# A change to a kernel

A Trainium2 kernel in Tile. Each change is traced through the code before it is run; then its result is given, and at the end why.

## The inputs

From the reference program:

~~~python
D_MODEL = 2048
BATCH = 1
SEQ = 256
DEPTH = 1
HEAD_DIM = 128
MLA_HEADS = D_MODEL // (2 * HEAD_DIM)
MOBA_HEADS = D_MODEL // (2 * HEAD_DIM)
MLA_NOPE = 128
MLA_ROPE = 64
MLA_V = 128
KV_RANK = 512
MOBA_BLOCK = 256
MOBA_TOPK = 3
Q_CHUNK = 128
MOBA_Q_CHUNK = 64
PLE_DIM = 256
ROPE_THETA = 10000.0
EPS = 1e-6
NEG = -1e30
D_FF = -(-8 * D_MODEL // (3 * 256)) * 256
MLA_Q_COLS = MLA_HEADS * (MLA_NOPE + MLA_ROPE)
MOBA_W = MOBA_HEADS * HEAD_DIM
MLA_OUT = MLA_HEADS * MLA_V
MIX_WIDTH = MLA_OUT + MOBA_W
IN_COLS = MLA_Q_COLS + KV_RANK + MLA_ROPE + 3 * MOBA_W
kernel_name = "hybrid_mla_moba_parallel_heads"
_drawn_inputs = setup_inputs
def setup_inputs(seed: int = 0) -> dict:
    key = jax.random.key(seed)
    ks = jax.random.split(key, 20)
    f32 = jnp.float32
    def w(k, shape, fan_in):
        return jax.random.normal(k, shape, f32) * (fan_in ** -0.5)
    def gain(k, shape):
        return 1.0 + 0.02 * jax.random.normal(k, shape, f32)
    x = jax.random.normal(ks[0], (BATCH, SEQ, D_MODEL), f32)
    p = jax.random.normal(ks[1], (DEPTH, BATCH, SEQ, PLE_DIM), f32)
    positions = jnp.broadcast_to(jnp.arange(SEQ, dtype=jnp.int32)[None, :], (BATCH, SEQ))
    return {
        "x": x,
        "p": p,
        "positions": positions,
        "attn_norm": gain(ks[2], (DEPTH, D_MODEL)),
        "w_in": w(ks[3], (DEPTH, D_MODEL, IN_COLS), D_MODEL),
        "kv_norm": gain(ks[4], (DEPTH, KV_RANK)),
        "w_ukv": w(ks[5], (DEPTH, KV_RANK, MLA_HEADS * (MLA_NOPE + MLA_V)), KV_RANK),
        "w_o": w(ks[6], (DEPTH, MIX_WIDTH, D_MODEL), MIX_WIDTH),
        "ffn_norm": gain(ks[7], (DEPTH, D_MODEL)),
        "w_gate": w(ks[8], (DEPTH, D_MODEL, D_FF), D_MODEL),
        "w_up": w(ks[9], (DEPTH, D_MODEL, D_FF), D_MODEL),
        "w_down": w(ks[10], (DEPTH, D_FF, D_MODEL), D_FF),
        "ple_norm": gain(ks[11], (DEPTH, D_MODEL)),
        "w_ple_gate": w(ks[12], (DEPTH, D_MODEL, D_MODEL), D_MODEL),
        "w_ple_proj": w(ks[13], (DEPTH, PLE_DIM, D_MODEL), PLE_DIM),
        "final_norm": gain(ks[14], (D_MODEL,)),
    }
def setup_inputs(seed=0):
    import zlib
    import numpy as np
    out = dict(_drawn_inputs(seed))
    spreads = {}
    factors = {'attn_norm': 8.0, 'kv_norm': 8.0, 'ffn_norm': 4.21, 'ple_norm': 8.0, 'final_norm': 2.786}
    for name, (base, spread) in spreads.items():
        noise = np.random.default_rng([zlib.crc32(name.encode()), seed]).standard_normal(out[name].shape)
        drawn = base * np.exp(spread * noise) if base else spread * noise
        out[name] = __import__('jax').numpy.asarray(drawn.astype(out[name].dtype))
    for name, factor in factors.items():
        out[name] = (out[name] * factor).astype(out[name].dtype)
    return out
~~~

## The kernel

This version passes the check below. Parts that the changes do not touch are left out, as marked.

~~~python
from contextlib import ExitStack
import concourse.bass as bass
import concourse.tile as tile
from concourse import mybir
from concourse._compat import with_exitstack
F32 = mybir.dt.float32
F32R = mybir.dt.float32r
BF = mybir.dt.bfloat16
I32 = mybir.dt.int32
AF = mybir.ActivationFunctionType
ALU = mybir.AluOpType
AX = mybir.AxisListType
PSUM = bass.MemoryType.PSUM
SEQ, D = 256, 2048
NT = SEQ // 128
KD = D // 128
HM, HB = 8, 8
NOPE, ROPE, DH = 128, 64, 128
RANK, PLE, DFF = 512, 256, 5632
C_KV = HM * (NOPE + ROPE)
C_PE = C_KV + RANK
C_QB = C_PE + ROPE
C_KB = C_QB + HB * DH
C_VB = C_KB + HB * DH
EPS = 1e-6
NEG = -1e30
MAGIC = 12582912.0
TWO_PI = 6.283185307179586
@with_exitstack
def kernel_body(ctx, tc, x, p, positions, attn_norm, w_in, kv_norm, w_ukv, w_o, ffn_norm,
                             w_gate, w_up, w_down, ple_norm, w_ple_gate, w_ple_proj, final_norm,
                             inv_freq, out):
    nc = tc.nc
    ctx.enter_context(tc.manual_schedule())
    const = ctx.enter_context(tc.tile_pool(name="const", bufs=1))
    wpool = ctx.enter_context(tc.tile_pool(name="wpool", bufs=3))
    big = ctx.enter_context(tc.tile_pool(name="big", bufs=1))
    work = ctx.enter_context(tc.tile_pool(name="work", bufs=2))
    small = ctx.enter_context(tc.tile_pool(name="small", bufs=2))
    psum = ctx.enter_context(tc.tile_pool(name="psum", bufs=1, space=PSUM))
    bank = [psum.tile([128, 512], F32, name=f"bank{i}") for i in range(8)]
    B = {"acc": bank[0:4], "rot": bank[4:8], "next": 0}
    def obank():
        b = B["rot"][B["next"] % len(B["rot"])]
        B["next"] += 1
        return b
    def swap_banks():
        n, rot = B["next"] % len(B["rot"]), B["rot"]
        B["acc"], B["rot"], B["next"] = rot[n:] + rot[:n], B["acc"], 0
    aT = [big.tile([128, KD, SEQ], F32R, name=f"aT{i}") for i in range(2)]
    xt = big.tile([128, NT, D], F32, name="x", tag="xh")
    x_v = x.rearrange("b (t q) d -> q (b t) d", q=128)
    def load_x(dst, c0, c1):
        nc.sync.dma_start(dst[:, :, c0:c1], x_v[:, :, c0:c1])
    jp = const.tile([128, 128], I32, name="jp")
    nc.gpsimd.iota(jp, pattern=[[1, 128]], base=0, channel_multiplier=-1)
    tabs = big.tile([128, 1152], F32, name="tabs", tag="tabs")
    cos, sin = (tabs[:, i:i + 128].rearrange("q (t f) -> q t f", t=NT) for i in (0, 128))
    kpeT, mask, inv, growa, growb = tabs[:, 256:512], tabs[:, 512:896], tabs[:, 896:960], tabs[0:16, 1024:1152], tabs[0:36, 1024:1152]
    nc.sync.dma_start(growa, attn_norm.rearrange("o (k q) -> (o k) q", q=128))
    load_x(xt, 0, 256)
    posi = const.tile([128, NT], I32, name="posi")
    def load_small():
        nc.gpsimd.tensor_copy(inv[:, 0:1], xt[:, 0, 256:257])
        nc.gpsimd.dma_start(inv, bass.AP(tensor=inv_freq.tensor, offset=inv_freq.offset, ap=[[0, 128], [1, 64]]))
        nc.gpsimd.dma_start(posi, positions.rearrange("o (t q) -> q (o t)", q=128))
        for g, r0, n in ((kv_norm, 0, 4), (ffn_norm, 4, 16), (ple_norm, 20, 16)):
            nc.gpsimd.dma_start(growb[r0:r0 + n], g.rearrange("o (k q) -> (o k) q", q=128))
    warm = const.tile([128, 1], F32, name="warm0")
    nc.vector.memset(warm, 0.0)
    nc.scalar.copy(warm, warm)
    ident = const.tile([128, 128], F32, name="ident")
    nc.vector.tensor_scalar(ident, jp, 0.0, None, op0=ALU.is_equal)
    nc.vector.memset(mask[:, 128:256], 0.0)
    nc.vector.tensor_scalar(mask[:, 0:128], jp, 0.0, NEG, op0=ALU.is_gt, op1=ALU.mult)
    nc.vector.tensor_scalar(mask[:, 256:384], jp, 0.0, NEG, op0=ALU.is_gt, op1=ALU.mult)
    gain = const.tile([128, 52], F32, name="gain")
    def gains(rows, c0):
        n = rows.shape[0]
        b = obank()
        nc.tensor.transpose(b[:, 0:n], rows, ident[:n, :n])
        nc.vector.tensor_copy(gain[:, c0:c0 + n], b[:, 0:n])
    zero = work.tile([128, 512], BF, name="junk", tag="junk")
    nc.vector.memset(zero, 0.0)
    def warm_up(n):
        wb = obank()
        for _ in range(n):
            nc.tensor.matmul(wb, zero[:, 0:128], zero, start=True, stop=True)
    warm_up(4)
    gains(growa, 0)
    G_ATT, G_KV, G_FFN, G_PLE = 0, 16, 20, 36
    def split_psum(hi, lo, ps, scale=None):
        if scale is None:
            nc.scalar.copy(hi, ps)
            nc.vector.tensor_tensor(lo, ps, hi.bitcast(F32), op=ALU.subtract)
        else:
            nc.scalar.mul(hi, ps, scale)
            nc.vector.scalar_tensor_tensor(lo, ps, scale, hi.bitcast(F32), op0=ALU.mult, op1=ALU.subtract)
    def act_transpose(src, k0, g0, dst, kd0=None, scaled=False, sums=None):
        kd0 = k0 if kd0 is None else kd0
        part = src[:, :, k0 * 128:k0 * 128 + 256]
        if scaled:
            part = S["nrm"][:, (k0 // 2) % 2]
        b = obank()
        for i in range(2):
# ... lines 106 to 108 left out
        if sums is None:
            for i in range(2):
                split_psum(dst[0][:, kd0 + i, :], dst[1][:, kd0 + i, :], b[:, i * 256:(i + 1) * 256],
                           gain[:, g0 + k0 + i:g0 + k0 + i + 1])
            return
        whole, some = S["nrm"][:, 2], S["nrm"][:, 3]
        for i in range(2):
            nc.scalar.mul(whole[:, i], b[:, i * 256:(i + 1) * 256], gain[:, g0 + k0 + i:g0 + k0 + i + 1])
        split_psum(dst[0][:, kd0:kd0 + 2, :], dst[1][:, kd0:kd0 + 2, :], whole)
        a11, a21, a12, a22 = (whole[:, i, t * 128:(t + 1) * 128] for i in range(2) for t in range(2))
        some = some.rearrange("q a (b c) -> q (a b) c", b=2)[:, 0:3]
# ... lines 120 to 125 left out
    def square_sum(src, acc):
        junk = work.tile([128, 512], BF, name="junk", tag="junk")
        nc.scalar.activation(junk[:, :src.shape[-1]], src, AF.Square, accum_out=acc)
    def make_rstd(ss, n, name):
        nt = ss.shape[1]
        v = small.tile([128, nt], F32, name="rs_v", tag="rs_v")
        nc.vector.tensor_reduce(v, ss, axis=AX.X, op=ALU.add)
        nc.vector.tensor_scalar(v, v, 1.0 / n, EPS, op0=ALU.mult, op1=ALU.add)
        s = small.tile([128, nt], F32, name="rs_s", tag="rs_s")
        nc.scalar.activation(s, v, AF.Sqrt)
        y = small.tile([128, nt], F32, name="rs_y", tag="rs_y")
        nc.vector.reciprocal(y, s)
        e = small.tile([128, nt], F32, name="rs_e", tag="rs_e")
# ... lines 139 to 141 left out
        r = const.tile([128, nt], F32, name=name)
        nc.vector.tensor_tensor(r, y, e, op=ALU.mult)
        return r
    units = []
    class Unit:
        pass
    def group(name, srcs, ks, chunks, lhs, evac, pool=None, singles=0, per=2, sums=None, sevens=(), adding=(),
              order=None, swap=False, bank0=0, deep=False):
        pairs = [ks[i:i + 1] for i in range(singles)] + [ks[i:i + per] for i in range(singles, len(ks), per)]
        st = {"banks": None, "begun": set()}
        for i, pr in enumerate(pairs):
            u = Unit()
            u.name, u.srcs, u.ks, u.chunks, u.lhs, u.st = name, srcs, pr, chunks, lhs, st
            u.first, u.last, u.evac, u.pool = i == 0, i == len(pairs) - 1, evac, pool
            u.order = order or [(c, t) for c in range(len(chunks)) for t in range(NT)]
            u.idx, u.store, u.again = i, None, None
            u.strassen, u.sevens_first, u.sevens_end = i in sevens, i in sevens[:1], i in sevens[-1:]
            u.mixed, u.sums, u.swap, u.bank0, u.deep, u.adding = len(sevens) > 0, sums, swap, bank0, deep, i in adding
            units.append(u)
    raw = {}
    RING = 12
    raws = [wpool.tile([128, 2048], F32, name=f"raw{i}", tag=f"raw{i}", bufs=1) for i in range(3)]
    ring = [wpool.tile([128, RING * 512], F32R, name=f"ring{p}", tag=f"ring{p}", bufs=1) for p in "hl"]
    more = []
    asking = [-1]
    def load(i):
        if i >= len(units) or units[i].again or i in raw:
            return
        u = units[i]
        u.asked = asking[0]
        n = sum(c1 - c0 for _, c0, c1 in u.srcs)
        nk = len(u.ks)
        if u.raw >= len(raws):
            raws.append(big.tile([128, 2048], F32, name=f"raw{u.raw}", tag=f"f1{'hl'[u.raw - 3]}"))
        r = raws[u.raw][:, 0:nk * n].rearrange("q (k c) -> q k c", k=nk)
        o = 0
        for w, c0, c1 in u.srcs:
            k0 = u.ks[0]
            nc.sync.dma_start(r[:, :, o:o + c1 - c0],
                              w[k0 * 128:(k0 + nk) * 128, c0:c1].rearrange("(k q) c -> q k c", q=128))
            o += c1 - c0
        raw[i] = r
    class Job:
        pass
    jobs, turns = [], []
    def plan(wide):
        last, at = {}, 0
        def job(i, kind, kks, places):
            nonlocal at
            u, jb = units[i], Job()
            jb.unit, jb.kind, jb.kks, jb.turn, jb.first = i, kind, kks, len(turns), None
            if u.store:
                jb.wait = len(turns) - 3
            else:
                top = RING + 4 if u.deep else RING
                while at >= top or (at < RING < at + places) or at + places > top:
                    at = 0 if at + 1 >= top else at + 1
                jb.first = at
                jb.wait = max(last.get(x, -1) for x in range(at, at + places))
                for x in range(at, at + places):
                    last[x] = len(turns)
                at += places
            jobs.append(jb)
            return jb
        order = [0, 1, 2]
        for i, u in enumerate(units):
            u.turns = []
            if u.again:
                continue
            if i == wide + 3:
                order = [3, 4] + order
            u.raw = order.pop(0)
            order.append(u.raw)
            nch, nk = len(u.chunks), len(u.ks)
            if u.strassen:
                todo = [[("11 22", (0,), 2)], [("21", (0,), 1)], [("t3 t1", (0,), 2)], [("t2 t4", (0,), 2)]]
            elif u.store or u.adding or not u.mixed:
                todo = [[("", tuple(range(nk)), nk * nch)]]
            else:
                todo = [[("", (kk,), nch)] for kk in range(nk)]
                if u.last:
                    todo = [[x for y in todo for x in y]]
            for t in todo:
                u.turns.append([job(i, *x) for x in t])
                turns.append(i)
    def parts_of(jb):
        u = units[jb.unit]
        if not hasattr(jb, "h"):
            c = sum(b - a for _, a, b in u.srcs)
            n = {"": c * len(jb.kks), "21": 512}.get(jb.kind, 1024)
            if jb.first is None:
                hl = [x.rearrange("q k c -> q (k c)") for x in parts_tile("wf", u.store, (len(jb.kks), c))]
            elif jb.first >= RING:
                if not more:
                    more.extend(big.tile([128, 2048], F32R, name=f"more{p}", tag=f"f2{p}") for p in "hl")
                o = (jb.first - RING) * 512
                hl = [x[:, o:o + n] for x in more]
            else:
                hl = [x[:, jb.first * 512:jb.first * 512 + n] for x in ring]
            jb.h, jb.l = hl
            for j, kk in enumerate(jb.kks if not jb.kind else ()):
                u.parts = getattr(u, "parts", {})
                u.parts[kk] = [x[:, j * c:j * c + c] for x in hl]
        return jb.h, jb.l
    def raw_of(jb):
        f = raw[jb.unit].rearrange("q k c -> q (k c)")
        c = f.shape[1] // len(units[jb.unit].ks)
        c0, c1 = {"11 22": (512, 1536), "21": (1536, 2048), "t3 t1": (0, 1024), "t2 t4": (1024, 2048),
                  "": (jb.kks[0] * c, (jb.kks[-1] + 1) * c)}[jb.kind]
        return f[:, c0:c1]
    def by_row_tile(n, *aps):
        return [x.rearrange("q (k c) -> q k c", k=n) for x in aps]
    def split_hi(jb, c0=0, c1=None, n=1):
        h, l, r = by_row_tile(n, *parts_of(jb), raw_of(jb))
        if units[jb.unit].adding:
            nc.scalar.mul(l, r, -1.0)
            nc.gpsimd.dma_start(l, r, accum_op=ALU.add)
        nc.scalar.copy(h[:, :, c0:c1], r[:, :, c0:c1])
    def split_lo(jb, c0=0, c1=None, n=1):
        if units[jb.unit].adding:
            return
        h, l, r = by_row_tile(n, *parts_of(jb), raw_of(jb))
        tt = nc.vector.tensor_tensor
        tt(l[:, :, c0:c1], r[:, :, c0:c1], h[:, :, c0:c1].bitcast(F32), op=ALU.subtract)
        if jb.kind in ("11 22", "21"):
            f = raw[jb.unit].rearrange("q k c -> q (k c)")
            b12, b11, b22, b21 = (f[:, 512 * j:512 * j + 512] for j in range(4))
            if jb.kind == "11 22":
                tt(b11, b12, b11, op=ALU.subtract)
                tt(b12, b12, b22, op=ALU.subtract)
                tt(b22, b22, b11, op=ALU.subtract)
            else:
                tt(b21, b21, b22, op=ALU.subtract)
    def split(jb):
        split_hi(jb)
        split_lo(jb)
    def three(b, xs, h, l, start, stop):
        xh, xl = xs
        nc.tensor.matmul(b, xh, h, start=start, stop=False)
        nc.tensor.matmul(b, xl, h, start=False, stop=False)
        nc.tensor.matmul(b, xh, l, start=False, stop=stop)
    def take_banks(u):
        banks = u.st["banks"] = u.st["banks"] or {}
        for j, ct in enumerate(u.order):
            if ct not in banks:
                banks[ct] = B["acc"][(j + u.bank0) % 4] if u.pool is None else obank()
    def begins(u, key):
        new = key not in u.st["begun"]
        u.st["begun"].add(key)
        return new
    def product(u, kks):
        end = u.last and kks[-1] == len(u.ks) - 1
        take_banks(u)
        parts = u.parts if not u.again else units[u.again].parts
        for c, t in u.order:
            c0, c1 = u.chunks[c]
            b = u.st["banks"][c, t][:, 0:c1 - c0]
            for kk in kks:
                h, l = parts[kk]
                three(b, u.lhs(u.ks[kk], t), h[:, c0:c1], l[:, c0:c1], begins(u, (c, t)), end and kk == kks[-1])
            if end:
                if u.mixed and u.evac is not gate_add:
                    us = S["U"][:, t, c0:c1]
                    nc.vector.tensor_tensor(us, us, b, op=ALU.add)
                    u.evac(c, t, c0, c1, us)
                else:
                    u.evac(c, t, c0, c1, b)
        if end and u.mixed:
            B["acc"], B["rot"], B["next"] = u.st["free"], [u.st["banks"][ct] for ct in u.order], 0
        elif end and u.swap:
            swap_banks()
    def seven(u, turn):
        st = u.st
        if turn == 0 and u.sevens_first:
            take_banks(u)
            n = B["next"] % 4
            st["free"] = B["rot"][n:] + B["rot"][:n]
            B["rot"], B["next"] = [st["banks"][0, 1]] if u.first else [], 0
            st.update(zip(("m1", "m7", "m5", "m6"), st["free"]))
        h, l = u.turns[turn][0].h, u.turns[turn][0].l
# ... lines 322 to 325 left out
        alone = {"m2": (1, 0), "m3": (0, 0), "m4": (1, 1)}
        for q, (m, xs) in enumerate(todo):
            b = st["banks"][alone[m]] if m in alone else st[m]
            three(b, xs, h[:, 512 * q:512 * q + 512], l[:, 512 * q:512 * q + 512], begins(u, alone.get(m, m)),
                  u.sevens_end and m not in alone)
        if turn == 3 and u.sevens_end:
            U = S["U"] = big.tile([128, NT, 1024], F32, name="U", tag="vb")
# ... lines 333 to 338 left out
            tt(c2[:, 1], c1[:, 1], st["m5"], op=ALU.add)
            B["rot"], B["next"] = st["free"], 0
    tasks, posts = [], []
    def add(gen, wait=0, front=False):
        tasks.insert(0 if front else len(tasks), [wait, gen])
    def step():
        for tk in list(tasks):
            if tk[0] > 0:
                tk[0] -= 1
                continue
            try:
                d = next(tk[1])
                tk[0] = (d or 1) - 1
            except StopIteration:
                tasks.remove(tk)
    def lhs_of(tiles):
        return lambda k, t: (tiles[0][:, k, t * 128:(t + 1) * 128], tiles[1][:, k, t * 128:(t + 1) * 128])
    def rotary_tables():
        pos = const.tile([128, NT], F32, name="pos")
        nc.gpsimd.tensor_copy(pos, posi)
        scr = work.tile([128, 4, NT, 64], F32, name="ra", tag="ra", bufs=1)
        ang, n, nh, pr = (scr[:, i] for i in range(4))
        eng = nc.gpsimd
        for t in range(NT):
            eng.tensor_scalar(ang[:, t], inv, pos[:, t:t + 1], None, op0=ALU.mult)
# ... lines 364 to 380 left out
        PI = 3.1415925
# ... lines 382 to 387 left out
    def rope(x1, x2, cs, sn, shape, o1=None, o2=None):
        n = 1
        for s in shape[1:]:
            n *= s
        names = "abc"[:len(shape) - 1]
        pat = f"q ({' '.join(names)}) -> q {' '.join(names)}"
        kw = {m: s for m, s in zip(names, shape[1:])}
        a = work.tile([128, 512], F32, name="ra", tag="ra", bufs=1)
# ... lines 396 to 406 left out
    att = big.tile([128, 3072], F32, name="att", tag="att")
    turn = {"P": 0, "pT": 0}
    rb_tile, kp_tile = att[:, 2304:2816], att[:, 2816:3072]
    def attention_tile(kind):
        n = turn[kind]
        turn[kind] += 1
        o = (n % 4) * 384 if kind == "P" else 1536 + (n % 2) * 384
        return att[:, o:o + 384]
    def scores(scale, qT, kT, qpe, pT):
# ... lines 416 to 422 left out
        P = attention_tile("P")
        nc.vector.scalar_tensor_tensor(P, s[:, 0:384], scale, mask, op0=ALU.mult, op1=ALU.add)
        nm = small.tile([128, 2], F32, name="nm", tag="nm")
        sm = small.tile([128, 2], F32, name="sm", tag="sm")
        cols = ((0, 128), (128, 384))
        for q, (c0, c1) in enumerate(cols):
            nc.vector.tensor_reduce(nm[:, q:q + 1], P[:, c0:c1], axis=AX.X, op=ALU.max, negate=True)
        for q, (c0, c1) in enumerate(cols):
            nc.scalar.activation(P[:, c0:c1], P[:, c0:c1], AF.Exp, bias=nm[:, q:q + 1],
                                 accum_out=sm[:, q:q + 1])
        yield 1
        ri = small.tile([128, 2], F32, name="ri", tag="ri")
        nc.vector.reciprocal(ri, sm)
        for q, (c0, c1) in enumerate(cols):
            nc.scalar.mul(P[:, c0:c1], P[:, c0:c1], ri[:, q:q + 1])
        yield 2
# ... lines 439 to 442 left out
    def values(v, pT, oT):
        o = obank()
        nc.tensor.matmul(o[:, 0:256], v(0), pT[:, 0:256], start=True, stop=False)
        nc.tensor.matmul(o[:, 128:256], v(1), pT[:, 256:384], start=False, stop=True)
        split_psum(oT[0], oT[1], o[:, 0:256])
# ... lines 448 to 451 left out
        def alloc():
            t.append(attention_tile("pT"))
            return t[0]
# ... lines 455 to 460 left out
    def head_moba(hh):
        def alloc():
            if "pTb" not in S:
                S["pTb"] = big.tile([128, 8, 384], F32, name="pTb", tag="xh")
            return S["pTb"][:, hh]
        yield from scores(DH ** -0.5, S["qk"][0][:, hh], S["qk"][1][:, hh], None, alloc)
        yield 1
        S["doneB"] += 1
    S = {"done": 0, "doneB": 0}
    ssx = const.tile([128, NT, 4], F32, name="ssx")
    ssc = const.tile([128, NT, 1], F32, name="ssc")
    def x_stats(j):
        for t in range(NT):
            square_sum(xt[:, t, j * 512:(j + 1) * 512], ssx[:, t, j:j + 1])
# ... lines 475 to 483 left out
                def rx():
                    S["rx"] = make_rstd(ssx, D, "rx")
# ... lines 486 to 488 left out
    def stage_tile(n):
        return big.tile([128, NT, n], F32, name="stage", tag="stage")
    def cs_b(tab, t, nh, half):
        src = tab[:, t, ::(64 // half)] if half != 64 else tab[:, t, :]
        return src[:, None, :].to_broadcast([128, nh, half])
    def after_ga():
        def g():
            st = S["ga"]
            S["qpT"] = big.tile([128, 2, 4, SEQ], F32, name="qpT", tag="f1l")
            ckt = big.tile([128, 2, 4, SEQ], F32R, name="ckvT", tag="f1h")
            ck = [ckt[:, 0], ckt[:, 1]]
            S["ckvT"] = ck
            for t in range(NT):
                square_sum(st[:, t, 0:512], ssc[:, t, 0:1])
            kp = kp_tile.rearrange("q (t a b) -> q t a b", t=NT, a=2)
            pe = st[:, :, 512:576]
            for i in range(2):
                rope(pe[:, :, 0:32], pe[:, :, 32:64], cos[:, :, ::2], sin[:, :, ::2], [128, NT, 32],
                     kp[:, :, i, 0:32], kp[:, :, i, 32:64])
            yield 1
            S["rc"] = make_rstd(ssc, RANK, "rc")
            act_transpose(st, 0, G_KV, ck)
            act_transpose(st, 2, G_KV, ck)
            yield 1
            b = obank()
            for t in range(NT):
                nc.tensor.transpose(b[:, t * 128:(t + 1) * 128], kp[:, t].rearrange("q a b -> q (a b)"), ident)
            nc.scalar.copy(kpeT, b[:, 0:256])
        add(g())
    def transpose_heads(src, col, n, dst):
        for i0 in range(0, n, 2):
            b = obank()
            for i in range(2):
                for t in range(NT):
                    nc.tensor.transpose(b[:, (2 * i + t) * 128:(2 * i + t + 1) * 128],
                                        src[:, t, col(i0 + i):col(i0 + i) + 128], ident)
            nc.scalar.copy(dst[:, i0:i0 + 2, :], b.rearrange("q (a s) -> q a s", a=2))
            yield 1
    def qk_tile():
        if "qk" not in S:
            S["qk"] = [big.tile([128, 8, SEQ], F32, name=f"qk{i}", tag=f"f2{'hl'[i]}") for i in range(2)]
        return S["qk"]
    def after_q_mla(half):
        def g():
            st = S["q"]
            qk = qk_tile()
            qpT = S["qpT"][:, half]
            qp = qpT[:, 0:2].rearrange("q i s -> q (i s)").rearrange("q (t h r) -> q t h r", t=NT, h=4)
            s4 = st.rearrange("q t (h r) -> q t h r", h=4)
            for t in range(NT):
                rope(s4[:, t, :, 128:160], s4[:, t, :, 160:192], cs_b(cos, t, 4, 32), cs_b(sin, t, 4, 32),
                     [128, 4, 32], qp[:, t, :, 0:32], qp[:, t, :, 32:64])
            yield 1
            yield from transpose_heads(st, lambda i: i * 192, 4, qk[0][:, 4 * half:4 * half + 4])
            b = obank()
            for j in range(2):
                for t in range(NT):
                    nc.tensor.transpose(b[:, (2 * j + t) * 128:(2 * j + t + 1) * 128],
                                        qp[:, t, 2 * j:2 * j + 2, :].rearrange("q a b -> q (a b)"), ident)
            for i in range(2):
                nc.gpsimd.memset(qpT[64 - 64 * i:128 - 64 * i, i::2], 0.0)
                nc.scalar.copy(qpT[64 * i:64 * i + 64, i::2], b[64 * i:64 * i + 64].rearrange("q (h s) -> q h s", h=2))
        add(g())
    def after_kv(half):
        def g():
            st = S["kv", half]
            qk = S["qk"]
            yield 1
            yield from transpose_heads(st, lambda i: i * 256, 4, qk[1][:, 4 * half:4 * half + 4])
            yield 1
            for i in range(4):
                add(head_mla(half, i), 0, True)
                yield 1
        add(g())
    def after_qk_moba(half):
        def g():
            st = S["qkb"]
            qk = S["qk"]
            s8 = st.rearrange("q t (h r) -> q t h r", r=128)
            for h0 in (0, 4):
                for t in range(NT):
                    sh = s8[:, t, h0:h0 + 4]
                    rope(sh[:, :, 0:64], sh[:, :, 64:128], cs_b(cos, t, 4, 64), cs_b(sin, t, 4, 64), [128, 4, 64])
                    yield 1
            yield 1
            while S["done"] < 4 + 4 * half:
                yield 1
            q = transpose_heads(st, lambda i: i * 128, 4, qk[0][:, 4 * half:4 * half + 4])
            k = transpose_heads(st, lambda i: 512 + i * 128, 4, qk[1][:, 4 * half:4 * half + 4])
            for _ in zip(q, k):
                yield 1
            while S["done"] < 8:
                yield 1
            for i in range(4):
                add(head_moba(4 * half + i), 0, True)
                if half == 0 or i != 1:
                    yield 1
        add(g())
    def parts_tile(name, slot, shape=(8, SEQ)):
        return [big.tile([128, *shape], F32R, name=name + s, tag=f"{slot}{s}") for s in "hl"]
    def after_v_moba():
        def g():
            S["oB"] = parts_tile("oB", "f1")
            v = S["vb"]
            for hh in range(8):
                while S["doneB"] <= hh:
                    yield 1
                values(lambda kt: v[:, kt, hh * 128:(hh + 1) * 128], S["pTb"][:, hh],
                       (S["oB"][0][:, hh, :], S["oB"][1][:, hh, :]))
                if hh % 2 == 1:
                    yield 1
            S["h"] = big.tile([128, NT, D], F32, name="h", tag="xh")
            for j in range(4):
                load_x(S["h"], j * 512, j * 512 + 512)
        add(g(), 1)
    def simple_evac(key, alloc, rstd, after, nb=4):
        left = {"n": nb}
        def f(c, t, c0, c1, b):
            if left["n"] == nb:
                S[key] = alloc()
            nc.scalar.mul(S[key][:, t, c0:c1], b, S[rstd][:, t:t + 1])
            left["n"] -= 1
            if left["n"] == 0:
                after()
        return f
# ... lines 614 to 617 left out
    def kv_alloc(half):
        if "uv" not in S:
            S["uv"] = big.tile([128, 2, NT, 1024], F32, name="uv", tag="xh")
        return S["uv"][:, half]
    def oM_alloc():
        S["oM"] = parts_tile("oM", "f0")
    oM_alloc()
    def ck_l(k, t):
        return lhs_of(S["ckvT"])(k, t)
    def ga_evac(c, t, c0, c1, b):
        if "ga" not in S:
            S["ga"] = stage_tile(576)
            S["vb"] = big.tile([128, NT, 1024], F32, name="vb", tag="vb")
        r = S["rx"][:, t:t + 1]
        if c == 0:
            nc.scalar.mul(S["ga"][:, t, 0:512], b, r)
        else:
            nc.scalar.mul(S["ga"][:, t, 512:576], b[:, 0:64], r)
            nc.scalar.mul(S["vb"][:, t, 0:384], b[:, 64:448], r)
            if t == 1:
                after_ga()
# ... lines 639 to 642 left out
          simple_evac(("kv", 0), lambda: kv_alloc(0), "rc", lambda: after_kv(0)))
    group("q1", [(wi, 768, 1536)], K16, [(0, 384), (384, 768)], a_l,
          simple_evac("q", lambda: stage_tile(768), "rx", lambda: after_q_mla(1)))
    group("u1", [(wu, 1024, 2048)], [0, 1, 2, 3], C2, ck_l,
          simple_evac(("kv", 1), lambda: kv_alloc(1), "rc", lambda: after_kv(1)))
    group("qk0", [(wi, C_QB, C_QB + 512), (wi, C_KB, C_KB + 512)], K16, C2, a_l,
          simple_evac("qkb", lambda: stage_tile(1024), "rx", lambda: after_qk_moba(0)))
    group("qk1", [(wi, C_QB + 512, C_KB), (wi, C_KB + 512, C_VB)], K16, C2, a_l,
          simple_evac("qkb", lambda: stage_tile(1024), "rx", lambda: after_qk_moba(1)))
    def v_evac(c, t, c0, c1, b):
        nc.scalar.mul(S["vb"][:, t, 384 + c0:384 + c1], b, S["rx"][:, t:t + 1])
        if (c, t) == (1, 1):
            after_v_moba()
    group("v", [(wi, C_VB + 384, C_VB + 1024)], K16, [(0, 320), (320, 640)], a_l, v_evac)
    def o_l(k, t):
        tl = S["oM"] if k < 8 else S["oB"]
        return lhs_of(tl)(k % 8, t)
    ssh = const.tile([128, NT, 4], F32, name="ssh")
    ssp = const.tile([128, NT, 4], F32, name="ssp")
    ssf = const.tile([128, NT, 5], F32, name="ssf")
    def add_evac(col0, ss, after):
        left = {"n": 4}
        def f(c, t, c0, c1, b):
            h = S["h"]
            hs = h[:, t, col0 + c0:col0 + c1]
            nc.vector.tensor_tensor(hs, hs, b, op=ALU.add)
            if ss is not None:
                q = (col0 + c0) // 512
                square_sum(hs, ss[:, t, q:q + 1])
            left["n"] -= 1
            if left["n"] == 0 and after is not None:
                after()
        return f
    def add_later(col0, after):
        left = {"n": 4}
        def f(c, t, c0, c1, b):
            if left["n"] == 4:
                S["copied"] = big.tile([128, NT, 1024], F32, name="copied", tag="vb")
            nc.scalar.copy(S["copied"][:, t, c0:c1], b)
            left["n"] -= 1
            if left["n"] == 0:
                nc.gpsimd.dma_start(S["h"][:, :, col0:col0 + 1024], S["copied"], accum_op=ALU.add)
                if after is not None:
                    after()
        return f
    def norm_half(k0, g0, ss=None, name=None):
        def after():
            def g():
                for k in range(k0, k0 + 8, 2):
                    act_transpose(S["h"], k, g0, aT)
                    if k == k0 and ss is not None:
                        S[name] = make_rstd(ss, D, name)
                    if k % 4 == 2:
                        yield 1
            add(g(), 1)
        return after
    SEVENS = 4
    def ffn_norm_half(k0):
        def after():
            def g():
                if k0 == 0:
                    S["nrm"] = stage_tile(1024).rearrange("q t (a b) -> q (t a) b", a=2).rearrange(
                        "q n (u v) -> q n u v", u=2)
                    S["sums"] = big.tile([128, 2, 4, 3, 128], F32R, name="sums", tag="att")
                    if SEVENS > 4:
                        S["sums4"] = big.tile([128, 2, SEVENS - 4, 3, 128], F32R, name="sums4", tag="tabs")
                    S["s4"] = big.tile([128, SEVENS, 128], F32, name="s4", tag="vb")
                    S["rs"] = make_rstd(ssh[:, :, 0:2], D // 2, "rs")
                    yield 1
                def scale(k):
                    for t in range(NT):
                        nc.scalar.mul(S["nrm"][:, (k // 2) % 2, t], S["h"][:, t, k * 128:k * 128 + 256], S["rs"][:, t:t + 1])
                scale(k0)
                if k0:
                    scale(k0 + 2)
                yield 1
                for k in range(k0, k0 + 8, 2):
                    sums = [*(sums_of(k, i) for i in range(2)), S["s4"][:, k // 2]] if k // 2 < SEVENS else None
                    act_transpose(S["h"], k, G_FFN, aT, scaled=True, sums=sums)
                    nx = k + (4 if k0 else 2)
                    if nx < k0 + 8:
                        scale(nx)
                    if k == 8:
                        rf = make_rstd(ssh, D, "rf0")
                        S["rf"] = const.tile([128, NT], F32, name="rf")
                        nc.vector.reciprocal(S["rf"], S["rs"])
                        nc.vector.tensor_tensor(S["rf"], S["rf"], rf, op=ALU.mult)
                    yield 1
            add(g(), 1 if k0 == 0 else 0)
        return after
    def sums_of(k, i):
        return S["sums"][:, i, k // 2] if k < 8 else S["sums4"][:, i, k // 2 - 4]
    def a_sums(k, j):
        if j == 3:
            return tuple(aT[i][:, k, 128:256] for i in range(2))
        return tuple(sums_of(k, i)[:, j] for i in range(2))
    def fourth_sums():
        split_psum(*(aT[i][:, 0:2 * SEVENS:2, 128:256] for i in range(2)), S["s4"])
    group("wo0", [(wo, 0, 1024)], K16, C2, o_l, add_evac(0, ssh, ffn_norm_half(0)))
    group("wo1", [(wo, 1024, 2048)], K16, C2, o_l, add_evac(1024, ssh, ffn_norm_half(8)), swap=True, deep=True)
    ffT = {}
    def gate_evac(c, t, c0, c1, b):
        if "ff" not in S:
            S["ff"] = stage_tile(1024)
        nc.scalar.activation(S["ff"][:, t, c0:c1], b, AF.Silu, scale=S["rf"][:, t:t + 1])
        if "s4" in S and (c, t) == (1, 1):
            fourth_sums()
            S.pop("s4")
    def gate_add(c, t, c0, c1, b):
        if "ff" not in S:
            S["ff"] = stage_tile(1024)
        nc.scalar.copy(S["ff"][:, t, c0:c1], b)
        if (c, t) == (0, 1):
            nc.gpsimd.dma_start(S["ff"], S["U"], accum_op=ALU.add)
            def silu():
                for i in range(NT):
                    nc.scalar.activation(S["ff"][:, i], S["ff"][:, i], AF.Silu, scale=S["rf"][:, i:i + 1])
                yield 1
            add(silu(), 4)
    def up_evac(ci, n, nb):
        left = {"n": nb}
        def f(c, t, c0, c1, b, off=0):
            st = S["ff"][:, t, c0 - off:c1 - off]
            nc.vector.scalar_tensor_tensor(st, b, S["rf"][:, t:t + 1], st, op0=ALU.mult, op1=ALU.mult)
            left["n"] -= 1
            if left["n"] == 0:
                turned = ff_transpose(ci, n, S.pop("ff"))
                if 0 < ci < 5:
                    S["turned"] = turned
                else:
                    add(turned, 1)
        return f
    def ff_transpose(ci, n, st):
        if ci == 5:
            ft = big.tile([128, 2, 6, SEQ], F32R, name="ffT", tag="att")
# ... lines 778 to 785 left out
                                        st[:, t, (k + i) * 128:(k + i + 1) * 128], ident)
            split_psum(tl[0][:, k:k + 2, :], tl[1][:, k:k + 2, :], b.rearrange("q (a s) -> q a s", a=2))
            if k % 4 == 2:
                yield 1
    def ff_l(k, t):
        ci, kk = divmod(k, 8)
        return lhs_of(ffT[ci])(kk, t)
    wg, wup, wd = w_gate[0], w_up[0], w_down[0]
    def mixed(name, order=((1, 0), (0, 0), (1, 1), (0, 1))):
        pairs = {'g0': '0 1 2 3 4 5 6 7'}.get(name, '4 5 S0 S1 6 S2 S3 7').split()
        n = [int(x.strip("S+")) for x in pairs]
        sevens = tuple(i for i, x in enumerate(pairs) if x[0] == "S")
        return dict(ks=[2 * x + i for x in n for i in range(2)], chunks=C2, lhs=a_l, sums=a_sums, sevens=sevens,
                    adding=tuple(i for i, x in enumerate(pairs) if x[-1] == "+"), order=list(order) if sevens else None,
                    swap=not sevens, deep=True)
    def gate(ci):
        group(f"g{ci}", [(wg, ci * 1024, ci * 1024 + 1024)], evac=gate_add if ci else gate_evac, **mixed(f"g{ci}"))
    def up(ci):
        group(f"u{ci}", [(wup, ci * 1024, ci * 1024 + 1024)], evac=up_evac(ci, 1024, 4), **mixed(f"u{ci}"))
    def gate_up(ci):
        c0 = ci * 1024
        ue = up_evac(ci, 512, 2)
        def both(c, t, a0, a1, b):
            if c == 0:
                gate_evac(c, t, a0, a1, b)
            else:
                ue(c, t, a0, a1, b, 512)
        group(f"gu{ci}", [(wg, c0, DFF), (wup, c0, DFF)], evac=both,
              **mixed(f"gu{ci}", order=((0, 0), (1, 0), (0, 1), (1, 1))))
    def down(k0, k1, name, ss=None, after=(None, None), halves=(0, 1)):
        for hc in halves:
            group(f"{name}{hc}", [(wd, hc * 1024, hc * 1024 + 1024)], list(range(k0, k1)), C2, ff_l,
                  (add_evac(hc * 1024, ss, after[hc]) if ss is not None else add_later(hc * 1024, after[hc])), swap=True, deep=True)
    for ci in range(5):
        gate(ci)
        if ci:
            down(8 * ci - 8, 8 * ci, f"d{ci}", halves=(0,))
        up(ci)
        if ci:
            down(8 * ci - 8, 8 * ci, f"d{ci}", after=(None, lambda: add(S.pop("turned"), 1)), halves=(1,))
    gate_up(5)
    down(32, 44, "dl", ssp, [norm_half(8 * hc, G_PLE, ssp if hc else None, "rp") for hc in range(2)])
    def p_l(k, t):
        return lhs_of([ffT[5][0][:, 4:6], ffT[5][1][:, 4:6]])(k, t)
    p_v = p[0, 0].rearrange("(t q) e -> q t e", q=128)
    def p_load():
        st = work.tile([128, NT, PLE], F32, name="ra", tag="ra", bufs=1)
        nc.sync.dma_start(st, p_v)
        fg = big.tile([128, D], F32, name="fg", tag="vb")
        S["fg"] = fg
        nc.sync.dma_start(fg, bass.AP(tensor=final_norm.tensor, offset=final_norm.offset, ap=[[0, 128], [1, D]]))
        yield 3
        b = obank()
        for i in range(2):
            for t in range(NT):
                nc.tensor.transpose(b[:, (2 * i + t) * 128:(2 * i + t + 1) * 128],
                                    st[:, t, i * 128:(i + 1) * 128], ident)
        split_psum(ffT[5][0][:, 4:6], ffT[5][1][:, 4:6], b.rearrange("q (a s) -> q a s", a=2))
    wpg, wpp = w_ple_gate[0], w_ple_proj[0]
    PE_B = {}
    def pe_evac(hc):
        def f(c, t, c0, c1, b):
            for o in range(0, 1024, 512):
                if c0 == o:
                    PE_B[hc * 1024 + c0, t] = b
        return f
    def pg_bank(b, t, col, n, off=0):
        st = S["sg"][:, t, col % 1024:col % 1024 + n]
        hs = S["h"][:, t, col:col + n]
        nc.scalar.activation(st, b[:, off:off + n], AF.Sigmoid, scale=S["rp"][:, t:t + 1])
        nc.vector.tensor_tensor(st, st, PE_B[col // 512 * 512, t][:, off:off + n], op=ALU.mult)
        nc.vector.tensor_tensor(hs, hs, st, op=ALU.add)
    def h_stats(t, col, n, i):
        square_sum(S["h"][:, t, col:col + n], ssf[:, t, i:i + 1])
    def times_gain(t, col):
        hs = S["h"][:, t, col:col + 512]
        nc.vector.tensor_tensor(hs, hs, S["fg"][:, col:col + 512], op=ALU.mult)
    def pg_evac(base):
        def f(c, t, c0, c1, b):
            if "sg" not in S:
                S["sg"] = stage_tile(1024)
            col = base + c0
            pg_bank(b, t, col, 512)
            def later():
                h_stats(t, col, 512, col // 512)
                yield 2
                times_gain(t, col)
            add(later(), 1)
            if base == 0 and (c, t) == (1, 1):
                S.pop("sg")
        return f
    def pg_last(c, t, c0, c1, b):
        h, col = S["h"], 1536
        v0 = small.tile([128, 1], F32, name="v0", tag="v0")
# ... lines 880 to 883 left out
        warm = small.tile([128, 1], F32, name="warm", tag="warm")
# ... lines 885 to 889 left out
        v1 = small.tile([128, 1], F32, name="v1", tag="v1")
        nc.vector.scalar_tensor_tensor(v1, ssf[:, t, 3:4], 1.0 / D, v0, op0=ALU.mult, op1=ALU.add)
        v = small.tile([128, 1], F32, name="v", tag="v")
        nc.vector.scalar_tensor_tensor(v, ssf[:, t, 4:5], 1.0 / D, v1, op0=ALU.mult, op1=ALU.add)
        s = small.tile([128, 1], F32, name="s", tag="s")
        nc.scalar.activation(s, v, AF.Sqrt)
        y = small.tile([128, 1], F32, name="y", tag="y")
        nc.vector.reciprocal(y, s)
        e = small.tile([128, 1], F32, name="e", tag="e")
# ... lines 899 to 902 left out
        r = small.tile([128, 1], F32, name="r", tag="r")
# ... lines 904 to 911 left out
    for base, n in ((0, 1024), (1024, 512)):
        group(f"pg{base}", [(wpg, base, base + n)], K16, C2[:n // 512], a_l, pg_evac(base), per=2048 // n)
        units_pe = len(units) - (3 if base else 4)
        group(f"pe{base}", [(wpp, base, base + 1024)], [0, 1], C2, p_l, pe_evac(base // 1024), pool="o")
        units.insert(units_pe, units.pop())
    n0 = len(units)
    group("pgf", [(wpg, 1536, 2048)], K16, [(0, 512)], a_l, pg_last, per=4, bank0=2)
    for t in range(NT):
        for i in range(4):
            if t:
                u = Unit()
                u.__dict__.update(units[n0 + i].__dict__)
                u.again = n0 + i
                units.append(u)
            units[n0 + 4 * t + i].order = [(0, t)]
            units[n0 + 4 * t + i].store = (None, "f2", None, "f0")[i] if not t else None
            units[n0 + 4 * t + i].bank0 = 2 + t
    wide = next(i for i, u in enumerate(units) if u.name == "g0")
    plan(wide)
    load(0)
    load(1)
    load_x(xt, 256, 512)
    load(2)
    load_small()
    load_x(xt, 512, 768)
    first = []
    for k in range(2):
        b = obank()
        first.append(b)
        for t in range(NT):
            nc.tensor.transpose(b[:, t * 128:(t + 1) * 128], xt[:, t, k * 128:(k + 1) * 128], ident)
    warm_up(4)
    split_psum(aT[0][:, 0, :], aT[1][:, 0, :], first[0][:, 0:256], gain[:, 0:1])
    split_hi(jobs[0], 0, 512)
    split_lo(jobs[0], 0, 512)
    split_psum(aT[0][:, 1, :], aT[1][:, 1, :], first[1][:, 0:256], gain[:, 1:2])
    split_hi(jobs[0], 512, 960)
    split_lo(jobs[0], 512, 960)
    split(jobs[1])
    add(prologue(), 1)
    nxt, j = 2, 0
    for i, u in enumerate(units):
        asking[0] = i
        load(i + 3)
        if i < 5:
            load_x(xt, 768 + 256 * i, 1024 + 256 * i)
        if u.name == "dl0" and u.idx == 2:
            add(p_load())
        for n in range(max(1, len(u.turns))):
            todo = []
            while nxt < len(jobs) and jobs[nxt].wait < j and jobs[nxt].unit <= i + 3 and \
                    (jobs[nxt].unit <= i + 2 or i >= wide and units[jobs[nxt].unit].asked < i):
                todo.append(jobs[nxt])
                nxt += 1
            summed = [jb for jb in todo if jb.kind in ("t3 t1", "t2 t4") and
                      any(x.unit == jb.unit and x.kind in ("11 22", "21") for x in todo)]
            ahead = [jb for jb in todo if jb not in summed] if i >= 5 else []
            for jb in ahead:
                split_hi(jb)
            if n % 2 == 0:
                step()
            for jb in todo:
                if i < 3:
                    for c0, c1 in units[jb.unit].chunks:
                        split_hi(jb, c0, c1, len(jb.kks))
                        split_lo(jb, c0, c1, len(jb.kks))
                    continue
                if jb not in ahead:
                    split_hi(jb)
                split_lo(jb)
            while posts:
                posts.pop()()
            done = jobs[nxt].unit - 1 if nxt < len(jobs) else len(units)
            for m in range(i + 4, min(done + 6, len(units)) if i >= wide else min(done + 4, wide + 3)):
                load(m)
            if u.strassen:
                seven(u, n)
            else:
                product(u, [kk for jb in u.turns[n] for kk in jb.kks] if u.turns else range(len(u.ks)))
            j += not u.again
_INS = ["x", "p", "positions", "attn_norm", "w_in", "kv_norm", "w_ukv", "w_o", "ffn_norm", "w_gate", "w_up",
        "w_down", "ple_norm", "w_ple_gate", "w_ple_proj", "final_norm"]
def kernel(**inputs):
    import numpy as np
    import concourse.bacc as bacc
    from concourse.bass_utils import run_bass_kernel_spmd
    nc = bacc.Bacc("TRN2", target_bir_lowering=False, num_devices=1)
    arrays, args = {}, []
    for name in _INS:
        a = np.ascontiguousarray(inputs[name])
        arrays[f"in_{name}"] = a
        args.append(nc.dram_tensor(f"in_{name}", a.shape, mybir.dt.from_np(a.dtype), kind="ExternalInput").ap())
    inv = (10000.0 ** (-(np.arange(64, dtype=np.float64) * 2.0 / 128.0))).astype(np.float32).reshape(1, 64)
    arrays["in_inv_freq"] = inv
    args.append(nc.dram_tensor("in_inv_freq", inv.shape, mybir.dt.from_np(inv.dtype), kind="ExternalInput").ap())
    o = nc.dram_tensor("out_h", (1, SEQ, D), F32, kind="ExternalOutput").ap()
# ... lines 1008 to 1012 left out
~~~

## The check

Each version is built for the chip and then run in the instruction-level simulator with its race detector on. The run must end, and the outputs must be finite and agree with the reference within bounds. A version can fail by a data race, a semaphore race, a deadlock, NaN or inf, wrong values, a read of memory that it has not written, or a refusal by the build. The simulator fills memory that was never written with NaN and refuses most reads of bytes that still belong to an earlier tile. Tile gives a tile its slot at its first write; tiles of one tag take their slots in the order in which the code first writes them, while other ready work may be reordered; a deadlock over slots is found when the kernel is built.

## Change 1, to the kernel above

~~~diff
--- before.py
+++ after.py
@@ -37,6 +37,7 @@
     big = ctx.enter_context(tc.tile_pool(name="big", bufs=1))
     work = ctx.enter_context(tc.tile_pool(name="work", bufs=2))
     small = ctx.enter_context(tc.tile_pool(name="small", bufs=2))
+    dram = ctx.enter_context(tc.tile_pool(name="dram", bufs=1, space=bass.MemoryType.DRAM))
     psum = ctx.enter_context(tc.tile_pool(name="psum", bufs=1, space=PSUM))
     bank = [psum.tile([128, 512], F32, name=f"bank{i}") for i in range(8)]
     B = {"acc": bank[0:4], "rot": bank[4:8], "next": 0}
@@ -193,8 +194,8 @@
             if u.store:
                 jb.wait = len(turns) - 3
             else:
-                top = RING + 4 if u.deep else RING
-                while at >= top or (at < RING < at + places) or at + places > top:
+                top = (RING + 8 if wide + 8 <= i < back else RING + 4) if u.deep else RING
+                while at >= top or any(at < x < at + places for x in (RING, RING + 4)) or at + places > top:
                     at = 0 if at + 1 >= top else at + 1
                 jb.first = at
                 jb.wait = max(last.get(x, -1) for x in range(at, at + places))
@@ -204,6 +205,7 @@
             jobs.append(jb)
             return jb
         order = [0, 1, 2]
+        back = next(i for i, u in enumerate(units) if u.name == "dl0")
         for i, u in enumerate(units):
             u.turns = []
             if u.again:
@@ -235,7 +237,9 @@
                 if not more:
                     more.extend(big.tile([128, 2048], F32R, name=f"more{p}", tag=f"f2{p}") for p in "hl")
                 o = (jb.first - RING) * 512
-                hl = [x[:, o:o + n] for x in more]
+                if o >= 2048 and len(more) == 2:
+                    more.extend(big.tile([128, 2, 2048], F32R, name="most", tag="xh")[:, p] for p in range(2))
+                hl = [x[:, o % 2048:o % 2048 + n] for x in more[2 * (o // 2048):][:2]]
             else:
                 hl = [x[:, jb.first * 512:jb.first * 512 + n] for x in ring]
             jb.h, jb.l = hl
@@ -681,7 +685,7 @@
             nc.scalar.copy(S["copied"][:, t, c0:c1], b)
             left["n"] -= 1
             if left["n"] == 0:
-                nc.gpsimd.dma_start(S["h"][:, :, col0:col0 + 1024], S["copied"], accum_op=ALU.add)
+                nc.gpsimd.dma_start(S["hd"][:, :, col0:col0 + 1024], S["copied"], accum_op=ALU.add)
                 if after is not None:
                     after()
         return f
@@ -728,6 +732,9 @@
                         nc.vector.reciprocal(S["rf"], S["rs"])
                         nc.vector.tensor_tensor(S["rf"], S["rf"], rf, op=ALU.mult)
                     yield 1
+                if k0:
+                    S["hd"] = dram.tile([128, NT, D], F32, name="hd")
+                    nc.gpsimd.dma_start(S["hd"], S["h"])
             add(g(), 1 if k0 == 0 else 0)
         return after
     def sums_of(k, i):
@@ -824,6 +831,9 @@
         if ci:
             down(8 * ci - 8, 8 * ci, f"d{ci}", after=(None, lambda: add(S.pop("turned"), 1)), halves=(1,))
     gate_up(5)
+    def h_back():
+        S["h"] = big.tile([128, NT, D], F32, name="h", tag="xh")
+        nc.gpsimd.dma_start(S["h"], S["hd"])
     down(32, 44, "dl", ssp, [norm_half(8 * hc, G_PLE, ssp if hc else None, "rp") for hc in range(2)])
     def p_l(k, t):
         return lhs_of([ffT[5][0][:, 4:6], ffT[5][1][:, 4:6]])(k, t)
@@ -955,6 +965,8 @@
         load(i + 3)
         if i < 5:
             load_x(xt, 768 + 256 * i, 1024 + 256 * i)
+        if u.name == "dl0" and u.idx == 1:
+            h_back()
         if u.name == "dl0" and u.idx == 2:
             add(p_load())
         for n in range(max(1, len(u.turns))):
~~~

### Trace

1. The hunks in order.
- A DRAM pool `dram` with `bufs=1` is opened.
- `plan`: `top` for deep units becomes `RING + 8` (20 places) for `wide + 8 <= i < back`, otherwise 16 as before. The no-straddle test now covers places 12 and 16.
- `back` is the index of the first `dl0` unit.
- `parts_of`: places 16 to 19 map to a new tile `most`, [128, 2, 2048] F32R, tag `xh`.
- `add_later`: the accumulating DMA targets `S["hd"]` instead of `S["h"]`.
- `ffn_norm_half(8)` ends by creating `S["hd"]` and copying `S["h"]` into it.
- `h_back` makes a new `h` on tag `xh` and loads it from `hd`.
- The main loop calls `h_back()` at `dl0`, idx 1.

2. Pool and space. `xh` already holds `xt`, [128, 2, 2048] F32, which is 16384 bytes per partition. `most` is 2*2048*4 = 16384 bytes, so the slot does not grow. `hd` lies in DRAM and takes no SBUF.

3. Index arithmetic in `parts_of`. For `jb.first` = 16, `o` = 2048; `more[2 * (o // 2048):][:2]` is `more[2:4]`, and `o % 2048` is 0. For 19 with one place, `o` = 3584, the offset is 1536 and the end is 2048. For 12 to 15, `o // 2048` is 0 and the first pair is picked as before. The list must have two entries before it is extended, and the `if not more` lines just above ensure that. A two-place job at 15 is refused by `at < 16 < at + 2`, and one at 19 by `at + places > top`. No slice leaves its half.

4. Names in `plan`. `back` is assigned after `def job` but before the first call, so the closure finds it. At the call to `plan(wide)` every unit exists, `dl0` included.

5. When is `most` first written? This matters because one slot serves `h` and then `most`: an access to the old `h` that is written in the code after the first write of `most` can leave the two waiting on each other.
First, the places. `wo0` is not deep and takes 4 places per unit (2 chunks by 2 ks) in a 12-place ring. Any misalignment ends at a wrap to 0, so `at` after `wo0` is 4, 8 or 12. `wo1` and `g0` are 16 units of 4 places in a 16-place ring, four whole turns, so `at` before unit `wide + 8` is again 4, 8 or 12, whatever the left-out groups contribute. Unit `wide + 8` (`u0`, pair 4) has two jobs of 2 places and ends at 16 at the latest. So the earliest job that can land on place 16 belongs to unit `wide + 9`, and only when `at` was 12.

6. When may that job be split? The condition is `jobs[nxt].unit <= i + 3`, so i = `wide + 6` at the earliest. Its wait is -1, since place 16 is new, so only the unit limit holds it back.

7. When is the copy to `hd` written? `ffn_norm_half(8)` is added with wait 0 in the product of unit `wide - 1`, the last of `wo1`. `g0` has no sevens, so each of its units has one turn and one `step()`.
- `wide`: `scale(8)`, `scale(10)`, yield.
- `wide + 1`: k = 8, `scale(12)`, the `rf` work.
- `wide + 2`: k = 10, `scale(14)`.
- `wide + 3` and `wide + 4`: k = 12 and 14.
- `wide + 5`: the loop ends, and `nc.gpsimd.dma_start(S["hd"], S["h"])` is written.
`yield 1` leaves a delay of 0, so no step is skipped.

8. Does `split_hi` for `ahead`, which runs before `step()`, get in first? At `wide + 5` it can reach unit `wide + 8`, which step 5 placed below 16. The first possible write of `most` is at `wide + 6`, one unit after the DMA. The margin is one iteration, but it does not depend on the unseen lines' unit counts.

9. Are there other accesses to the old `h` later? `ffn_norm_half(0)` starts one wait after `wo0` and ends about iteration `wide - 1`. `act_transpose` is partly left out, but with `scaled=True` its printed lines take `part` from `S["nrm"]`. `add_evac` of `wo1` ended at `wide - 1`. `add_later` now uses `hd`. Nothing else printed reads `S["h"]` until the `dl` groups. `most` therefore gets the slot once the copy DMA completes.

10. Could the wait of the ACT copy on that DMA form a cycle? The DMA on the GpSimd queue needs only completed `h` writes; nothing it needs is issued later on ACT. Later GpSimd accumulations come behind it and need `U` or `copied`, written after. No cycle forms.

11. Order on `hd`. The Trainium skill says that two DMAs through one engine or queue are not ordered, and that an accumulate reads its destination and writes it later, so a completion wait is needed. Does anything order them here? `hd` is a pool tile, so the copy, the `d1` to `d4` accumulations into columns 0:1024 or 1024:2048, and the final read are tracked accesses of one tile, with waits generated for read-after-write and write-after-write. `S["hd"]` is set at `wide + 5`, and the first `add_later` comes after `u0` and `g1`. The copy writes all [128, 2, 2048] elements, so no accumulate meets unwritten bytes.

12. Legality. Accumulating DMA is confined to GpSimd, and it is issued there. Source and destination are both F32, and the shapes [128, 2, 1024] match. `h_back` and the copy are plain DMAs on the same queue, with 128 as the outer dimension.

13. Return of `h`. `h_back()` runs at `dl0` idx 1. Any job in `most` belongs to a unit below `back`; its matmuls are written by iteration `back - 1`, so all readers of `most` precede the first write of the new `h`. The last accumulate, `d4` half 1, precedes `gate_up(5)`, so it also precedes the load. `dl0` has 12 ks and six units; its evacuation, at idx 5, is the first use, and it looks up `S["h"]` at call time. The later `norm_half`, `pg` and `pgf` lines use the new tile.

14. Ring reuse. After `back`, `at` may be 16 to 20; `at >= top` then sends it to 0. A reused place takes its wait from `last`, and tile tracking covers write-after-read. More places let jobs run earlier, but units stay within i + 3, and `load(m)` goes no further than `done + 5`, which shares a raw buffer with unit `done`, already split. The `summed` rule still holds back t-jobs of one batch until the in-place differences are written.

15. Weighing. No fault survives. The riskiest new access is the first write of `most` in the slot of `h`; it is closed by `jobs[nxt].unit <= i + 3` together with unit `wide + 8` ending by place 16, which puts it after the copy at `wide + 5`. Residual risk lies in how DRAM tiles are tracked around accumulating DMAs. The forecast is a pass.

Verdict before the run: it passes the check (chance of passing: 86 in 100).

### Result

The version deadlocked.

~~~text
DeadlockException: Deadlock detected!
Tile most_3120 (needed by I-3123, InstTensorTensor from kernel.py::269) is waiting for a slot of tag 'xh' of pool 'big' (bufs=1); all of that tag's slots are held by most_3119.
If the tiles on a line above must be live at the same time, raise bufs= for their tag or give some of them another tag.
  line 1020, in kernel: with tile.TileContext(nc) as tc:
~~~

## Trying a fix

The message says that `most_3120`, wanted by I-3123, an InstTensorTensor at line 269, waits for the one slot of tag `xh`, which `most_3119` holds. These are two tiles of the same name. The added line `more.extend(big.tile([128, 2, 2048], F32R, name="most", tag="xh")[:, p] for p in range(2))` calls `big.tile` inside the generator, once per `p`. So `more[2]` is half 0 of one tile and `more[3]` half 1 of another. `split_hi` writes `h` into the first; the subtract in `split_lo` writes `l` into the second, while later matmuls need both. A repair must allocate one tile and slice it twice; another slot would cost 16384 bytes for unused halves. The older `more.extend` is sound: each call has its own `f2` tag.

~~~diff
--- before.py
+++ after.py
@@ -239,5 +239,6 @@
                 o = (jb.first - RING) * 512
                 if o >= 2048 and len(more) == 2:
-                    more.extend(big.tile([128, 2, 2048], F32R, name="most", tag="xh")[:, p] for p in range(2))
+                    most = big.tile([128, 2, 2048], F32R, name="most", tag="xh")
+                    more.extend(most[:, p] for p in range(2))
                 hl = [x[:, o % 2048:o % 2048 + n] for x in more[2 * (o // 2048):][:2]]
             else:
~~~

With one call, both halves belong to a single tile of 16384 bytes, so `h` and `l` share the slot that the message shows already granted after the old `h`. The space total is unchanged. What the build had not yet reached may still fail: the return of `h` at `dl0` idx 1, which is safe if every matmul on `most` is written before it, and the accumulating DMAs into `hd`. Both look ordered by program order and tile tracking, so a pass is likely. Chance of passing: 87 in 100.

The patched version passed the check.

The run confirms that one allocation, sliced for both halves, builds and gives outputs within bounds; the patched version was not run on a chip. The return of `h` at `dl0` idx 1 and the accumulations into `hd` passed in the same run, though neither was tested alone. The patch cures the fault and keeps the 20 places. The printed code shows no other place to mend.

## Why change 1 failed

The rule that decides the case is that two SBUF tiles of one tag cannot be live together when that tag has only one slot; here the one slot comes from the pool's `bufs=1` and the slot rules of the check. Before the change these lines were protected: `more` held two tiles as well, but their tags, `f2h` and `f2l`, differ, so each had a slot of its own.

On a chip. The build stops while the instructions are being ordered, so no program exists and nothing reaches a chip.

The trace in hindsight. Step 1 called `most` "a new tile" and step 2 counted it as one tile of 16384 bytes, where the line made two; step 3 checked only indices: "The list must have two entries before it is extended". Neither asked how often `big.tile(...)` runs, which evaluating the expression for p = 0 and p = 1 would have shown. Steps 5 to 9 and 15 examined the hand-over from `h` to `most`, and so looked at the wrong pair of tiles in the slot; the patched version passed with that hand-over unaltered.

To carry over. When a tile allocation stands inside a comprehension or generator, count the calls and compare tiles live together under one tag with its `bufs`; hoist the call if the slices are meant to share one tile.
